# A change to a kernel

A Trainium2 kernel in raw Bass. Each change is traced through the code before it is run; then its result is given, and at the end why.

## The inputs

From the reference program:

~~~python
D_MODEL = 1024
BATCH = 1
SEQ = 512
DEPTH = 2
N_EVEN = (DEPTH + 1) // 2
N_ODD = DEPTH // 2
GDN_HEAD_DIM = 128
GDN_WIDTH = D_MODEL // 2
GDN_HEADS = GDN_WIDTH // GDN_HEAD_DIM
CONV_K = 4
CHUNK = 64
S5_WIDTH = D_MODEL - GDN_WIDTH
S5_GROUP = 16
S5_GROUPS = S5_WIDTH // S5_GROUP
S5_STATE = 64
SB_HEAD_DIM = 128
SB_HEADS = D_MODEL // SB_HEAD_DIM
QBLOCK = 128
FFN_HIDDEN = -(-8 * D_MODEL // (3 * 256)) * 256
EVEN_IN = 4 * GDN_WIDTH + 2 * GDN_HEADS + S5_WIDTH
NORM_EPS = 1e-6
kernel_name = "hybrid_gdn_s5_stickbreak_adaln"
~~~

The reference program's inputs, by name, type and shape:

~~~text
x: float32 [1, 512, 1024]
c: float32 [1, 1024]
ada_w: float32 [2, 1024, 6144]
ada_b: float32 [2, 6144]
norm_mix_w: float32 [2, 1024]
norm_ffn_w: float32 [2, 1024]
ffn_w_in: float32 [2, 1024, 5632]
ffn_w_out: float32 [2, 2816, 1024]
hy_w_in: float32 [1, 1024, 2568]
hy_conv_w: float32 [1, 4, 1536]
hy_a_log: float32 [1, 4]
hy_dt_bias: float32 [1, 4]
hy_head_norm_w: float32 [1, 128]
s5_lam_re: float32 [1, 32, 64]
s5_lam_im: float32 [1, 32, 64]
s5_log_dt: float32 [1, 32]
s5_b_re: float32 [1, 32, 64, 16]
s5_b_im: float32 [1, 32, 64, 16]
s5_c_re: float32 [1, 32, 16, 64]
s5_c_im: float32 [1, 32, 16, 64]
s5_d: float32 [1, 512]
s5_glu_w: float32 [1, 512, 512]
s5_glu_b: float32 [1, 512]
hy_w_out: float32 [1, 1024, 1024]
sb_w_in: float32 [1, 1024, 3072]
sb_w_out: float32 [1, 1024, 1024]
final_norm_w: float32 [1024]
~~~

## The kernel

This version passes the check below. Parts that the changes do not touch are left out, as marked.

~~~python
from contextlib import ExitStack
import numpy as np
import concourse.bass as bass
from concourse import mybir
F32 = mybir.dt.float32
F32R = mybir.dt.float32r
I32 = mybir.dt.int32
ALU = mybir.AluOpType
ACT = mybir.ActivationFunctionType
AX = mybir.AxisListType
P = 128
T = 512
D = 1024
KT = D // P
TT = T // P
F = 2816
W = 512
NH = 4
# ... lines 19 to 26 left out
B_U, B_QKV, B_Z, B_GLU, B_OUT0, B_FF0 = 0, 4, 16, 20, 24, 32
# ... lines 28 to 50 left out
def trunk(nc, x, c, ada_w, ada_b, norm_mix_w, norm_ffn_w, ffn_w_in, ffn_w_out, hy_w_in, hy_conv_w,
# ... lines 52 to 55 left out
    with ctx:
        base = -(-nc.sbuf_base // 64) * 64
        def at(name, offset, shape, dt=F32):
            return nc.alloc_sbuf_tensor_at(name, shape, dt, offset=base + round(offset * KB))
# ... lines 60 to 73 left out
        ada_first = [at(f"ada_first{g}", o, [P, 4, D]) for g, o in enumerate((48, 96, 138, 80))]
# ... lines 75 to 98 left out
        ys_hi, ys_lo = at("ys_hi", 154, [P, 4, T], F32R), at("ys_lo", 182, [P, 4, T], F32R)
        ada0_in = [at(f"ada0_in{s}", 178 + 4 * s, [P, 1024]) for s in range(2)]
        ada0_acc = [at("ada0_acc0", 186, [P, 1024]), at("ada0_acc1", 194.5, [P, 1024])]
        conv = at("conv", 96, [P, 3, NH, T])
        z_act = at("z_act", 170, [P, NH, T])
# ... lines 104 to 111 left out
        o_n, o_z = gdn("o_n", 120), at("o_z", 128, [P, NH, T])
        mo_hi, mo_lo = at("mo_hi", 72, [P, NH, T], F32R), at("mo_lo", 80, [P, NH, T], F32R)
        sb_qk = at("sb_qk", 144, [P, 2, 4, T])
# ... lines 115 to 120 stand in the diff
        ident_r, below_r = at("ident_r", 118, [P, P], F32R), at("below_r", 118.5, [P, P], F32R)
        out_tok = at("out_tok", 64, [P, TT, D])
        cursor = [190.0]
# ... lines 124 to 127 left out
        ident, ones, triu, tril, below = (small(n, [P, P])
                                          for n in ("ident", "ones", "triu", "tril", "below"))
        bd_lower = small("bd_lower", [P, P])
        level = [small(f"level{i}", [P, P]) for i in range(3)]
        tmp = [small(f"tmp{i}", [P, T]) for i in range(2)]
        S = at("S", 194.5, [P, NH, P])
        sq = small("sq", [P, T])
        skip = at("skip", 194.5, [GH, G, GH])
        sq_sum = small("sq_sum", [P, T])
        diag = small("diag", [P, TT, P])
        vec_a, vec_b = at("vec_a", 174.0, [96, P]), at("vec_b", 174.5, [93, P])
        ba_row = at("ba_row", 136, [8, T])
# ... lines 140 to 142 left out
        c_col, c_act = small("c_col", [P, 8]), small("c_act", [P, 8])
# ... lines 144 to 146 left out
        ba = small("ba", [P, TT, 8])
        beta, g_log, gc, gc_exp, k_fac, s_fac = (small(n, [P, TT, NH]) for n in (
            "beta", "g_log", "gc", "gc_exp", "k_fac", "s_fac"))
        g_t = [at(f"g_t{i}", 177.5 + 0.0625 * i, [P, TT, NH]) for i in range(2)]
# ... lines 151 to 154 left out
        bd_upper = small("bd_upper", [P, P])
        lam = at("lam", 184, [P, 12, PAIRS])
        q_pw = at("q_pw", 200.5, [P, 2, SC, PAIRS])
# ... lines 158 to 163 stand in the diff
        TAP_BANKS, W_BANKS = (1, 7, 4, 5), (5, 7, 4)
        CONV, NMIX, NFFN, NFIN, GLUB, HNW = 0, 48, 64, 80, 88, 92
        banks = ctx.enter_context(nc.psum_tensor("banks", [P, 8, T], F32))
        bank = [banks[:, i, :] for i in range(8)]
# ... lines 168 to 174 left out
        block_done, block_free = sem("block_done"), sem("block_free")
        x_in, vec_in, c_in, lam_in, bc_in, gdn_in = (sem(n) for n in (
# ... lines 177 to 179 left out
        vec_t, vec_ready, c_ready = sem("vectors_turned"), sem("vectors_ready"), sem("c_ready")
# ... lines 181 to 183 left out
        first_ld = [sem(f"ada_first{g}_loaded") for g in range(8)]
# ... lines 185 to 187 left out
        sq_zero, shift_sum = sem("square_sums_zeroed"), sem("shift_columns_summed")
        ada_used, mod_sum, mod_done = sem("ada_tiles_used"), sem("mod_summed"), sem("mod_ready")
        sq_done, sq_added, ss_done = sem("squares_ready"), sem("squares_added"), sem("mean_square_ready")
# ... lines 191 to 208 left out
        g_done, gc_sum, gc_diff, gates = (sem(n) for n in (
# ... lines 210 to 232 left out
        g_abs, g_ln, beta_done, o_red, oz_done, glu_hi = (sem(n) for n in (
# ... lines 234 to 260 left out
        def _(sp):
# ... lines 262 to 273 left out
            def ada0_tile(part, t):
                n = 8 * part + t
                if n >= 18:
                    sp.wait_ge(ada_used, n - 1)
                src = ada_w[0].rearrange("(p t) n -> p t n", t=8)[:, t, part * D:(part + 1) * D]
                sp.dma_start(ada0_in[n % 2][:, :], src).then_inc(ada0_ld[n % 2], 16)
# ... lines 280 to 284 left out
            for g in range(8):
                rows = ada_w[0].rearrange("(p t) n -> p t n", t=8)[:, 2 * (g % 4):2 * (g % 4) + 2, :]
                sp.dma_start(ada_first[g // 2][:, 2 * (g % 2):2 * (g % 2) + 2, :],
# ... lines 288 to 296 left out
            for t in range(4):
                sp.wait_ge(block_free, B_U + t + 1)
# ... lines 299 to 308 left out
            for t in range(8):
                ada0_tile(2, t)
                if t % 4 == 3:
# ... lines 312 to 324 stand in the diff
                for t in range(8):
                    ada0_tile(part, t)
            for i in range(SC):
# ... lines 328 to 383 left out
        def _(pe):
# ... lines 385 to 388 left out
            def gemm(b, s, j, rhs_hi, rhs_lo, k_tiles=KT, width=256, units=1, last_tile=None):
# ... lines 390 to 392 left out
                for k in range(k_tiles):
                    if last_tile is not None and k == k_tiles - 1:
                        pe.wait_ge(block_free, last_tile)
# ... lines 396 to 400 left out
            def four_blocks(slot, unit, rhs_hi, rhs_lo, k_tiles=KT, first=False):
                for s in range(2):
                    slot_ready(slot + s)
                    for j in range(2):
                        r = 2 * s + j
                        if not first:
                            pe.wait_ge(block_free, unit + r - 3)
                        gemm(r, s, j, rhs_hi, rhs_lo, k_tiles)
            def as_tiles_come(slot, unit, n, pair, halves_of):
                slot_ready(slot)
                if unit > 0:
                    for two in range(2):
                        pe.wait_ge(block_free, unit + two - 3)
# ... lines 414 to 421 left out
            def norm(n, mods=()):
                def mod_columns(part):
                    for k in range(KT):
                        last = pe.matmul(bank[3][:, 8 * part + k:8 * part + k + 1],
                                         ada1_acc[:, (part % 3) * D + k * P:(part % 3) * D + (k + 1) * P],
                                         ones[:, 0:1], start=True, stop=True)
                    return last
                pe.wait_ge(sq_added, 8 * (n + 1))
                for c_ in range(TT):
                    last = pe.matmul(bank[6][:, c_:c_ + 1], sq_sum[:, c_ * P:(c_ + 1) * P],
                                     ones[:, 0:1], start=True, stop=True)
                last.then_inc(ss_done, 1)
                if mods:
                    pe.wait_ge(ada_used, 64)
                    mod_columns(mods[0])
                pe.wait_ge(diag_done, n + 1)
                pe.matmul(bank[6][:, :], ones[:, :], diag[:, :, :].rearrange("p c i -> p (c i)"),
# ... lines 439 to 443 left out
            def mod_parts(part, accs, n_used, b=7):
                for n, acc in enumerate(accs):
                    pe.wait_ge(ada_used, n_used[n])
                    for k in range(KT):
                        m = 8 * (part + n) + k
                        last = pe.matmul(bank[b][:, m:m + 1], acc[:, k * P:(k + 1) * P], ones[:, 0:1],
                                         start=True, stop=True)
                last.then_inc(mod_sum, 1)
            pe.wait_ge(consts, 1)
            pe.wait_ge(dt_done, 1)
            for n in range(3):
                last = pe.transpose(bank[5][:, 16 * n:16 * n + 16], lam_raw[:, n, :], ident[0:16, 0:16])
            last.then_inc(lam_t, 1)
            def shift_tile(t):
                pe.wait_ge(first_ld[t // 2], 16)
                if t == 0:
                    pe.wait_ge(c_ready, 1)
# ... lines 461 to 470 stand in the diff
                    pe.wait_ge(x_done, k - 3)
                for t in range(TT):
                    last = pe.transpose(bank[k % 4][:, t * P:(t + 1) * P], x_tok[:, t, k * P:(k + 1) * P],
                                        ident[:, :])
                last.then_inc(x_t, 1)
                if k == 3:
                    shift_tile(0)
                    shift_tile(1)
            shift_tile(2)
            shift_tile(3)
            for k in range(KT):
# ... lines 482 to 484 left out
                    pe.wait_ge(xn_done, k - 3)
                for t in range(TT):
# ... lines 487 to 498 stand in the diff
            as_tiles_come(0, B_U, 0, (0, 1), lambda w_: w_[:, :].rearrange("p (k two m) -> p k two m", k=KT, two=2))
            pe.wait_ge(lam_exp, 1)
# ... lines 501 to 509 left out
            for part, b in enumerate((4, 6)):
                for q in range(4):
                    last = pe.transpose(bank[b][:, q * P:(q + 1) * P], c_raw[:, part, q, :], ident[:, :])
            last.then_inc(c_t, 1)
            def ba_turned():
                pe.wait_ge(c_done, 1)
                for t in range(TT):
                    last = pe.transpose(bank[6][:, 300 + 8 * t:308 + 8 * t], ba_row[:, t * P:(t + 1) * P],
                                        ident[0:8, 0:8])
# ... lines 519 to 522 left out
            def w_turned(first, n):
                pe.wait_ge(wt_done, 2)
                pe.wait_ge(ba_copied, 1)
                for q in range(first, first + n):
# ... lines 527 to 531 left out
                    for r in range(4):
                        i = 4 * (q % 4) + r
                        last = pe.transpose(bank[W_BANKS[q % 3]][:, r * P:(r + 1) * P],
                                            src[:, i, :, :].rearrange("p j h -> p (j h)"), ident[:, :])
                    last.then_inc(wt_t_done, 1)
            def blocks_then(slot, unit, then):
                for s in range(2):
                    slot_ready(slot + s)
                    for j in range(2):
                        r = 2 * s + j
                        pe.wait_ge(block_free, unit + r - 3)
                        gemm(r, s, j, hn_hi, hn_lo)
                        if r in then:
                            then[r]()
            blocks_then(2, B_QKV, {0: lambda: w_turned(0, 3), 1: after_second, 2: lambda: w_turned(6, 2)})
            pe.wait_ge(w_done, 8)
            pe.wait_ge(g_abs, 1)
# ... lines 549 to 559 left out
            def squares_summed(w_, heads):
                for hd in heads:
                    pe.wait_ge(qk_sq, NH * w_ + hd + 1)
                    for c_ in range(TT):
                        last = pe.matmul(bank[6 - w_][:, TT * hd + c_:TT * hd + c_ + 1],
                                         tmp_o[hd % 2][:, c_ * P:(c_ + 1) * P], ones[:, 0:1],
                                         start=True, stop=True)
                    last.then_inc(qk_sum, 1)
            def taps():
                pe.wait_ge(bb_done, 1)
                pe.wait_ge(v_done, 1)
                pe.wait_ge(g_abs, 1)
                pe.wait_ge(both_done, 1)
                pe.wait_ge(p_done, 4)
                pe.wait_ge(block_free, B_QKV + 6)
# ... lines 575 to 583 left out
            def gate_sums():
                pe.wait_ge(k_done, 4)
                pe.wait_ge(g_done, 1)
# ... lines 587 to 599 stand in the diff
            def product(name, hd, f, n=TT):
                q, b, _ = gp(name, hd)
                if q >= 4:
# ... lines 603 to 606 left out
            def turn(name, hd, src):
                product(name, hd, lambda o, c_: pe.transpose(o, src[:, hd, c_, :], ident[:, :]))
# ... lines 609 to 656 left out
                pe.wait_ge(x0_done, hd + 1)
                mul("x1", hd, DbT, X)
            for hd in range(NH):
# ... lines 660 to 667 stand in the diff
                mul("x2", hd, DaT, X)
# ... lines 669 to 674 stand in the diff
                mul("x3", hd, DbT, X)
            pe.wait_ge(ys_done, 1)
            pe.wait_ge(mod_done, 3)
# ... lines 678 to 702 left out
            for c_ in range(TT):
                for hd in range(NH):
                    if c_ == 0:
# ... lines 706 to 710 left out
                        pe.wait_ge(block_free, B_OUT0)
# ... lines 712 to 766 left out
            def ffn(layer, slot, unit, n):
                for half, n_f in enumerate(HALVES):
                    def hidden_blocks(i, s):
                        slot_ready(slot + 2 * i + s)
                        for two in range(2):
                            r = 2 * s + two
                            pe.wait_ge(block_free, unit + 4 * i + r - 3)
# ... lines 774 to 794 left out
                    if layer == 1 and half == 1:
                        for m in range(KT):
                            s = m % 4
                            slot_ready(slot + m)
                            pe.wait_ge(block_free, unit + 2 * m - 3)
# ... lines 800 to 804 left out
                    with pe.Fori(0, 2) as i:
                        for s in range(4):
                            slot_ready(slot + 4 * i + s)
                            pe.wait_ge(block_free, unit + 8 * i + 2 * s - 3)
# ... lines 809 to 814 left out
            def project(p_, m):
# ... lines 816 to 819 left out
                pe.wait_ge(block_free, unit - 1)
# ... lines 821 to 837 left out
            def scores(hd):
                if hd % 2 == 0:
                    pe.wait_ge(block_free, B_SB + 3 * hd + 6)
# ... lines 841 to 873 left out
            def first_heads(m):
# ... lines 875 to 877 left out
                pe.wait_ge(block_free, B_OUT1 + m - 1)
# ... lines 879 to 942 left out
            pe.wait_ge(sq_added, 8 * 4 + KT - 1)
            sum_squares(sq_sum, 7).then_inc(ss_done, 1)
            to_tokens(KT - 1)
            pe.wait_ge(sq_done, 8 * 4)
            sum_squares(sq, 6).then_inc(ss_done, 1)
        @block.scalar
        def _(act):
            count = [0]
            def step(ins):
                count[0] += 1
                ins.then_inc(act_step, 1)
                act.wait_ge(act_step, count[0])
# ... lines 955 to 965 left out
            act.dma_start(vec_a[:, :], ada_b.rearrange("l (k p) -> (l k) p", p=P)).then_inc(vec_in, 16)
            act.dma_start(vec_b[NMIX:NMIX + 16, :], norm_mix_w.rearrange("l (k p) -> (l k) p", p=P))\
               .then_inc(vec_in, 16)
            act.dma_start(vec_b[NFFN:NFFN + 16, :], norm_ffn_w.rearrange("l (k p) -> (l k) p", p=P))\
               .then_inc(vec_in, 16)
            act.wait_ge(lam_in, 48)
            act.activation(lam_raw[:, 2, :].rearrange("i (two p) -> i two p", two=2),
                           lam_raw[:, 3, 0:2].unsqueeze(2).to_broadcast([16, 2, GP]), ACT.Exp).then_inc(dt_done, 1)
            act.dma_start(vec_b[NFIN:NFIN + 8, :], final_norm_w.rearrange("(k p) -> k p", p=P))\
               .then_inc(vec_in, 16)
            act.dma_start(vec_b[GLUB:GLUB + 4, :], s5_glu_b[0].rearrange("(k p) -> k p", p=P))\
               .then_inc(vec_in, 16)
            act.dma_start(vec_b[HNW:HNW + 1, :], hy_head_norm_w).then_inc(vec_in, 16)
            act.dma_start(vec_b[CONV:CONV + 48, :], hy_conv_w[0].rearrange("j (b p) -> (j b) p", p=P))\
               .then_inc(vec_in, 16)
            act.wait_ge(c_in, 16)
            act.activation(c_act[:, :], c_col[:, :], ACT.Silu).then_inc(c_ready, 1)
# ... lines 983 to 996 left out
            act.activation(rstd[:, :], ss[:, :], ACT.Sqrt, bias=EPS_C, scale=1.0 / D).then_inc(sd_done, 1)
# ... lines 998 to 1005 left out
            for t in range(TT):
                act.activation(x_tok[:, t, :], x_tok[:, t, :], ACT.Copy, scale=rstd[:, t:t + 1]).then_inc(xn_tok, 1)
# ... lines 1008 to 1014 left out
            def hi(n, s, width=2048, first=False):
                act.wait_ge(raw_in[s], raw_value(n))
                if not first:
                    act.wait_ge(block_done, 2 * (n - 1))
                act.activation(whi[s][:, 0:width], raw[s][:, 0:width], ACT.Copy).then_inc(hi_done, 1)
# ... lines 1020 to 1025 left out
            def norm_hi(n, shift, tiles=range(KT)):
                for k in tiles:
                    act.wait_ge(h_scaled, 8 * n + k + 1)
                    act.activation(hn_hi[:, k, :], tmp[k % 2][:, :], ACT.Identity,
                                   bias=mod[:, shift + k:shift + k + 1]).then_inc(hi_norm, 1)
# ... lines 1031 to 1033 left out
            def square(value, n, m, i=None):
                at_ = m if i is None else m + 4 * i
                act.wait_ge(block_free, value)
                act.wait_ge(sq_added, 8 * n + at_)
                act.activation(sq[:, :], h[:, at_, :], ACT.Square).then_inc(sq_done, 1)
            act.wait_ge(h_scaled, 1)
            for k in range(KT):
                act.activation(hn_hi[:, k, :], x_n[:, k, :], ACT.Identity, bias=mod[:, k:k + 1],
                               scale=n_scale[:, k:k + 1]).then_inc(hi_norm, 1)
# ... lines 1043 to 1046 left out
            act.activation(neg_a[:, :], neg_a[:, :], ACT.Exp).then_inc(neg_a_done, 1)
            for r in range(4):
                act.wait_ge(block_done, B_U + r + 1)
                act.activation(u_perm[:, r, :, :], perm(bank[r]), ACT.Copy).then_inc(block_free, 1)
# ... lines 1051 to 1054 left out
            def squares(n):
# ... lines 1056 to 1059 left out
                act.activation(tmp_o[hd % 2][:, :], conv[:, w_, hd, :], ACT.Square).then_inc(qk_sq, 1)
            def qkv(i):
                def tap(r):
                    act.wait_ge(block_done, B_QKV + 4 * i + r + 1)
                    if i == 0 and r == 0:
                        act.wait_ge(u_out, 64)
                    w3 = vb[:, CONV + 36 + r + 4 * i:CONV + 37 + r + 4 * i]
                    act.activation(conv[:, i, r, :], bank[r], ACT.Identity, scale=w3).then_inc(conv_tap, 1)
                def silu(r):
                    act.wait_ge(block_free, B_QKV + 4 * i + r + 1)
                    act.activation(conv[:, i, r, :], conv[:, i, r, :], ACT.Silu).then_inc(silu_done, 1)
                def squares_of_last(r):
                    if i > 0:
                        squares(4 * (i - 1) + r)
                        squares(4 * (i - 1) + r + 1)
                tap(0)
                if i == 0:
                    w_copied(0, 3)
                tap(1)
                squares_of_last(0)
                silu(0)
                hi_at(4, i, 2, 0)
                if i == 0:
                    w_copied(3, 3)
                tap(2)
                silu(1)
                if i == 0:
                    w_copied(6, 2)
                tap(3)
                squares_of_last(2)
                silu(2)
                hi_at(5, i, 2, 1)
                silu(3)
# ... lines 1093 to 1098 left out
            qkv(0)
            for q in range(4):
                act.wait_ge(p_sum, q + 1)
                dst = (s_re, s_im)[q // 2]
# ... lines 1103 to 1112 stand in the diff
                for par in range(2):
# ... lines 1114 to 1125 stand in the diff
                q, b, _ = gp(name, hd)
                act.wait_ge(gdn_done, q + 1)
                act.activation(dst[:, hd, :, :], bank[b].rearrange("p (c i) -> p c i", c=TT), func)\
                   .then_inc(drained[q % 4], 1)
            def drain_scaled(name, hd, dst, scale):
                q, b, _ = gp(name, hd)
                act.wait_ge(gdn_done, q + 1)
                for c_ in range(TT):
                    last = act.activation(dst[:, hd, c_, :], bank[b][:, c_ * P:(c_ + 1) * P], ACT.Copy,
                                          scale=scale[:, hd, c_:c_ + 1])
                last.then_inc(drained[q % 4], 1)
            for hd in range(NH):
                act.wait_ge(dec_raw, hd + 1)
                act.activation(dec[:, hd, :, :], dec[:, hd, :, :], ACT.Exp).then_inc(dec_exp, 1)
                drain("gr", hd, qdT, ACT.Exp)
# ... lines 1141 to 1143 left out
            for r in range(4):
                act.wait_ge(block_done, B_Z + 4)
                act.activation(z_act[:, r, :], bank[r], ACT.Silu).then_inc(block_free, 1)
            hi(10, 0, 1024)
            hi(11, 1, 1024)
# ... lines 1149 to 1164 left out
            for r in range(4):
# ... lines 1166 to 1168 left out
                act.activation(tmp[r % 2][:, :], bank[r], ACT.Sigmoid,
                               bias=vb[:, GLUB + r:GLUB + r + 1]).then_inc(block_free, 1)
# ... lines 1171 to 1180 left out
            for hd in range(NH):
# ... lines 1182 to 1184 left out
                act.activation(tmp_o[hd % 2][:, :], bank[hd], ACT.Square).then_inc(o_sq_done, 1)
            act.wait_ge(o_eps, 1)
            act.activation(o_rn[:, :, :], o_ss[:, :, :], ACT.Sqrt).then_inc(o_root, 1)
# ... lines 1188 to 1197 left out
            def ffn(layer, slot, unit, n):
                act.preload_act_table(ACT.Silu)
                hidden = FT * layer
                for half, n_f in enumerate(HALVES):
                    with act.Fori(0, n_f // 2) as i:
                        for s in range(2):
                            m = hidden + 2 * i + s
                            act.wait_ge(block_done, unit + 4 * i + 2 * s + 1)
                            act.activation(tmp[0][:, :], bank[2 * s], ACT.Silu).then_inc(gate_act, 1)
# ... lines 1207 to 1235 left out
            def projected(p_, m):
# ... lines 1237 to 1239 left out
                if kind < 2:
                    act.activation(sb_qk[:, kind, n + j, :], bank[b], ACT.Copy,
                                   scale=float(P) ** -0.5 if kind == 0 else 1.0).then_inc(block_free, 1)
                else:
                    act.activation(sb_v[:, 2 * j:2 * j + 2, n:n + 2, :],
                                   bank[7 - j].rearrange("p (t h d) -> p t h d", t=2, h=2), ACT.Copy)\
                       .then_inc(block_free, 1)
# ... lines 1247 to 1250 left out
            def scores(hd):
# ... lines 1252 to 1256 left out
                act.activation(e_b[:, :], e_b[:, :], ACT.Exp).then_inc(sbe, 1)
                act.wait_ge(sbe, hd + 1)
                act.activation(e_b[:, :], e_b[:, :], ACT.Ln, bias=ONE_C).then_inc(sb_spe, 1)
# ... lines 1260 to 1264 left out
            def weights_of(hd):
                act.wait_ge(sb_w, hd + 1)
                act.activation(w_b[:, :], w_b[:, :], ACT.Exp).then_inc(sb_p, 1)
# ... lines 1268 to 1296 left out
            hi(68, 0, 1536)
            softplus_hi(7)
            weights_of(6)
            hi(69, 1, 1536)
            weights_of(7)
# ... lines 1302 to 1317 stand in the diff
            act.activation(rstd[:, :], ss[:, :], ACT.Sqrt, bias=EPS_C, scale=1.0 / D).then_inc(sd_done, 1)
            act.wait_ge(fin_rstd, 1)
            act.activation(out_tok[:, 3, :], out_tok[:, 3, :], ACT.Copy, scale=rstd[:, 3:4]).then_inc(tok_act, 1)
        @block.vector
        def _(dve):
            count = [0]
            def step(ins):
                count[0] += 1
                ins.then_inc(dve_step, 1)
                dve.wait_ge(dve_step, count[0])
            TTO, TS, STT = dve.tensor_tensor, dve.tensor_scalar, dve.scalar_tensor_tensor
            MUL, ADD, SUB, MAX, MIN = ALU.mult, ALU.add, ALU.subtract, ALU.max, ALU.min
# ... lines 1330 to 1335 left out
            step(TS(L(2), L(2), -87.0, 87.0, MAX, MIN))
            step(TS(L(4), L(2), 1.0 / float(np.log(2)), ROUND, MUL, ADD))
            step(TS(L(4), L(4), ROUND, None, SUB))
            step(STT(L(5), L(4), -LN2_1, L(2), MUL, ADD))
            step(STT(L(5), L(4), -LN2_2, L(5), MUL, ADD))
            step(TS(L(6), L(5), 1.0 / 7, 1.0, MUL, ADD))
            for n in range(6, 0, -1):
                step(STT(L(6), L(6), 1.0 / n, L(5), MUL, MUL))
                step(TS(L(6), L(6), 1.0, None, ADD))
            step(TS(L(7).bitcast(I32), L(4), 127.0, 8388608.0, ADD, MUL))
            step(TTO(L(6), L(6), L(7), MUL))
            step(TS(L(4), L(3), 1.0 / TWO_PI, ROUND, MUL, ADD))
            step(TS(L(4), L(4), ROUND, None, SUB))
# ... lines 1349 to 1351 left out
            step(TS(L(8), L(5), -PI_BELOW, PI_BELOW, MAX, MIN))
            step(TS(L(7), L(5), float(np.pi / 2), None, ADD))
            step(TS(L(9), L(7), PI_BELOW, TWO_PI, ALU.is_gt, MUL))
            step(TTO(L(7), L(7), L(9), SUB))
            TS(L(7), L(7), -PI_BELOW, PI_BELOW, MAX, MIN).then_inc(lam_exp, 1)
            step(TTO(L(9), L(0), L(0), MUL))
            step(TTO(L(4), L(1), L(1), MUL))
            step(TTO(L(9), L(9), L(4), ADD))
            step(dve.reciprocal(L(9), L(9)))
# ... lines 1361 to 1367 stand in the diff
                if n < 16:
                    dve.wait_ge(first_ld[n // 2], 16)
                    src = ada_first[n // 4][:, n % 4, :]
# ... lines 1371 to 1378 stand in the diff
                        .then_inc(ada_used, 1)
            def mod_parts(n, part, parts=2):
                dve.wait_ge(mod_sum, n + 1)
                c_ = slice(8 * part, 8 * (part + parts))
                b = 3 if n in (2, 4) else 7
                TTO(mod[:, c_], bank[b][:, c_], ada_bias[:, c_], ADD).then_inc(mod_done, 1)
            def add_square(n, k):
                dve.wait_ge(sq_done if n else x_done, (8 * (n - 1) + k + 1) if n else k + 1)
                TTO(sq_sum[:, :], sq_sum[:, :], sq[:, :], ADD).then_inc(sq_added, 1)
            def lo(n, s, width=2048):
                dve.wait_ge(hi_done, n + 1)
                TTO(wlo[s][:, 0:width], raw[s][:, 0:width], whi[s][:, 0:width].bitcast(F32), SUB)\
                    .then_inc(lo_done, 1)
            def lo_half(n, half):
                dve.wait_ge(hi_done, n + 1)
                s, c_ = n % 2, slice(1024 * half, 1024 * half + 1024)
                return TTO(wlo[s][:, c_], raw[s][:, c_], whi[s][:, c_].bitcast(F32), SUB)
            def norm_diag(n):
                dve.wait_ge(sd_done, n + 1)
                step(dve.reciprocal(rstd[:, :], rstd[:, :]))
                TTO(diag[:, :, :], ident[:, :].unsqueeze(1).to_broadcast([P, TT, P]), bc(rstd[:, :], P), MUL)\
                    .then_inc(diag_done, 1)
            def norm_apply(n, scale_w, shift, slot=None):
# ... lines 1402 to 1412 left out
                def rest(k):
                    dve.wait_ge(hi_norm, 8 * n + k + 1)
                    STT(hn_lo[:, k, :], tmp[k % 2][:, :], mod[:, shift + k:shift + k + 1],
                        hn_hi[:, k, :].bitcast(F32), ADD, SUB).then_inc(hn_done, 1)
# ... lines 1417 to 1443 left out
            for src, by, dst, n in ((1, 1, 2, 1), (1, 2, 3, 2), (1, 4, 5, 4)):
# ... lines 1445 to 1451 left out
                step(TTO(dr, dr, t0, SUB))
# ... lines 1453 to 1465 left out
            step(TTO(bb_re[:, :, :], bb_re[:, :, :], t0, SUB))
# ... lines 1467 to 1472 left out
            def w_rows(part, half):
                a_, b_, dst, op = ((pr, pi, wt_re, SUB), (pi, pr, wt_im, ADD))[part]
                ii = slice(8 * half, 8 * half + 8)
                def b4(x_):
                    return x_[:, ii, :].unsqueeze(2).to_broadcast([P, 8, SC, GH])
                def p4(x_):
                    return x_[:, ii, :].unsqueeze(3).to_broadcast([P, 8, SC, GH])
                d_ = dst[:, ii, :, :]
                t_ = wt_t[:, :].rearrange("p (i j h) -> p i j h", i=8, j=SC)
                if part and not half:
                    dve.wait_ge(wt_done, 1)
                step(TTO(t_, b4(bb_im), p4(b_), MUL))
                step(TTO(d_, b4(bb_re), p4(a_), MUL))
                last = TTO(d_, d_, t_, op)
                if half:
# ... lines 1488 to 1494 stand in the diff
            dve.tensor_copy(ada_bias[:, :], bank[7][:, 96:192])
            dve.tensor_copy(vb[:, :], bank[7][:, 192:285]).then_inc(vec_ready, 1)
            for t in range(4, 8):
                ada0_tile(1, t)
            dve.wait_ge(shift_sum, 1)
            lo(0, 0)
# ... lines 1501 to 1506 left out
            for k in range(KT):
                if k >= 2:
                    dve.wait_ge(hn_done, k - 1)
                TS(tmp[k % 2][:, :], x_n[:, k, :], n_scale[:, k:k + 1], mod[:, k:k + 1], MUL, ADD)\
                    .then_inc(h_scaled, 1)
                dve.wait_ge(hi_norm, k + 1)
                dve.wait_ge(h_scaled, k + 1)
                TTO(hn_lo[:, k, :], tmp[k % 2][:, :], hn_hi[:, k, :].bitcast(F32), SUB).then_inc(hn_done, 1)
# ... lines 1515 to 1520 stand in the diff
            lo(2, 0)
            lo(3, 1)
# ... lines 1523 to 1539 left out
            def conv_block(i, r):
                dve.wait_ge(conv_tap, 4 * i + r + 1)
                for s in range(1, 4):
                    w_ = CONV + 12 * (3 - s) + 4 * i + r
                    d_ = conv[:, i, r, s:T]
                    last = STT(d_, bank[r][:, 0:T - s], vb[:, w_:w_ + 1], d_, MUL, ADD)
                    if s < 3:
                        step(last)
                last.then_inc(block_free, 1)
                if r == 1:
                    lo(4 + 2 * i, 0)
                if r == 3:
                    lo(5 + 2 * i, 1)
# ... lines 1553 to 1560 left out
            step(dve.tensor_copy(ba[:, :, :], bank[6][:, 300:332].rearrange("p (c n) -> p c n", c=TT)))
            dve.wait_ge(gdn_in, 32)
            dve.wait_ge(neg_a_done, 1)
            a4 = ba[:, :, NH:2 * NH]
            step(TTO(a4, a4, dt_b[:, :].unsqueeze(1).to_broadcast([P, TT, NH]), ADD))
            step(TS(g_t[0][:, :, :], a4, -1.0, None, MUL))
            TTO(g_t[0][:, :, :], g_t[0][:, :, :], a4, MAX).then_inc(g_abs, 1)
# ... lines 1568 to 1582 left out
            for t in range(2):
                ada0_tile(2, t)
            conv_block(1, 2)
# ... lines 1586 to 1602 stand in the diff
            step(TTO(skip[:, :, :], skip[:, :, :], ident[0:GH, 0:GH].unsqueeze(1).to_broadcast([GH, G, GH]), MUL))
            TTO(m_in[0:GH, :, 0:GH], m_in[0:GH, :, 0:GH], skip[:, :, :], ADD).then_inc(skip_done, 1)
            dve.wait_ge(skip_done, 1)
            for r in range(1, 4):
# ... lines 1607 to 1612 stand in the diff
            dve.wait_ge(qk_sum, 2 * NH)
            TS(q_eps[:, :, :].rearrange("p h c -> p (h c)"), bank[6][:, 0:16], EPS, P * EPS, ADD, MUL)\
                .then_inc(q_cols, 1)
            step(TS(k_root[:, :, :].rearrange("p h c -> p (h c)"), bank[5][:, 0:16], EPS, None, ADD))
            step(dve.reciprocal(k_gain[:, :, :], k_root[:, :, :]))
            dve.wait_ge(beta_done, 1)
            step(TTO(k_gain[:, :, :], k_gain[:, :, :], beta[:, :, :].rearrange("p c h -> p h c"), MUL))
            TS(k_minus[:, :, :], k_gain[:, :, :], -1.0, None, MUL).then_inc(k_cols, 1)
            for t in range(4):
                ada0_tile(4, t)
# ... lines 1623 to 1628 left out
            for hd in range(NH):
                src, _ = product("gr", hd)
                for c_ in range(TT):
                    last = TS(dec[:, hd, c_, :], src[:, c_, :], gc[:, c_, hd:hd + 1], 0.0, SUB, MIN)
# ... lines 1633 to 1636 left out
            for t in range(4, 6):
                ada0_tile(4, t)
# ... lines 1639 to 1649 left out
            for t in range(6, 8):
                ada0_tile(4, t)
            for hd in range(NH):
                wait_drained(dve, "gr", hd)
# ... lines 1654 to 1660 stand in the diff
            for hd in range(NH):
                src, free = product("l", hd)
                TTO(Da[:, hd, :, :], src, bd_lower[:, :].unsqueeze(1).to_broadcast([P, TT, P]), MUL)\
                    .then_inc(free, 1)
                wait_drained(dve, "l", hd)
                TTO(X[:, hd, :, :], ident[:, :].unsqueeze(1).to_broadcast([P, TT, P]), Da[:, hd, :, :], SUB)\
                    .then_inc(x0_done, 1)
            def onto(name, dst, op):
# ... lines 1669 to 1680 stand in the diff
            TTO(ys_lo[:, :, :], y_s5[:, :, :, :].rearrange("p k j c -> p k (j c)"),
                ys_hi[:, :, :].bitcast(F32), SUB).then_inc(ys_done, 1)
            onto("x3", X, ADD)
            for r in range(4):
                dve.wait_ge(block_free, B_GLU + r + 1)
                TTO(y_s5[:, r, :, :], y_s5[:, r, :, :], tmp[r % 2][:, :].rearrange("p (j c) -> p j c", j=SC),
                    MUL).then_inc(glu_mul, 1)
            for lv in range(3):
# ... lines 1689 to 1692 left out
                if lv == 0:
                    for r in range(4):
                        dve.wait_ge(glu_hi, r + 1)
                        TTO(perm(ys_lo[:, r, :]), y_s5[:, r, :, :], perm(ys_hi[:, r, :].bitcast(F32)), SUB)\
                            .then_inc(mix_s5, 1)
                if lv < 2:
                    onto(f"xc{lv}", X, SUB)
                onto(f"xtc{lv}", XT, SUB)
                if lv < 2:
                    lo(12 + lv, lv)
# ... lines 1703 to 1732 left out
            for hd in range(NH):
                dve.wait_ge(mo_hi_done, hd + 1)
                TTO(mo_lo[:, hd, :], o_z[:, hd, :], mo_hi[:, hd, :].bitcast(F32), SUB).then_inc(mo_done, 1)
            def residual(value, b, gate, m, units=1):
                dve.wait_ge(block_done, value)
                STT(h[:, m, :], bank[b], mod[:, bass.ds(gate + m, 1)], h[:, m, :], MUL, ADD)\
                    .then_inc(block_free, units)
# ... lines 1740 to 1747 left out
            def ffn(layer, slot, unit, n, gate):
                hidden = FT * layer
                for half, n_f in enumerate(HALVES):
# ... lines 1751 to 1754 left out
                    def hidden_tiles(i, with_ada):
                        for s in range(2):
# ... lines 1757 to 1759 left out
                            dve.wait_ge(block_free, unit + 4 * i + 2 * s)
# ... lines 1761 to 1763 left out
                            TTO(ff_lo[:, 2 * i + s, :], tmp[1][:, :], ff_hi[:, 2 * i + s, :].bitcast(F32), SUB)\
                                .then_inc(block_free, 2)
                            if with_ada:
                                dve.wait_ge(ada1_ld[s], 64 * half + 16 * i)
                                dve.wait_ge(ada_used, 46 + 8 * half + s + 2 * i)
                                STT(ada1_acc[:, :], ada1_in[s][:, :], c_act[:, bass.ds(i * 2 + (s - 2), 1)],
                                    ada1_acc[:, :], MUL, ADD).then_inc(ada_used, 1)
# ... lines 1771 to 1780 left out
                    else:
                        for m in range(KT):
                            residual(unit + 2 * m + 2, m % 4, gate, m, units=2)
                            if final:
                                if m >= 2:
                                    dve.wait_ge(fin_t, m - 1)
                                dve.wait_ge(block_free, unit + 2 * m + 2)
# ... lines 1788 to 1806 left out
            def softplus_lo(hd):
                dve.wait_ge(sb_hi, hd + 1)
                TTO(sp_lo[:, :], e_b[:, :], sp_hi[:, :].bitcast(F32), SUB).then_inc(sb_lo, 1)
            def exponents(hd):
# ... lines 1811 to 1813 left out
                TTO(w_b[:, :], zb[hd % 2][:, :], flat[:, 3 * T:3 * T + 1280], SUB).then_inc(sb_w, 1)
            def out_lo(hd):
                dve.wait_ge(sbo_hi, hd + 1)
                TTO(ff_lo[:, hd, :], bank[hd % 2], ff_hi[:, hd, :].bitcast(F32), SUB).then_inc(sbo_done, 1)
            def next_lo(p_, kind):
                if p_ < 4:
                    n = 56 + 3 * p_ + kind
                    lo(n, n % 2)
# ... lines 1822 to 1843 left out
            lo(68, 0, 1536)
# ... lines 1845 to 1847 left out
            lo(69, 1, 1536)
            exponents(7)
            first_heads(4)
            out_lo(6)
# ... lines 1852 to 1859 stand in the diff
                    dve.wait_ge(block_done, B_OUT1 + 8 + (m + 1) // 2)
                last = STT(h[:, m, :], bank[(m, 13 - m)[m >= 6]], mod[:, 64 + m:65 + m], h[:, m, :], MUL, ADD)
                if m < 2:
# ... lines 1863 to 1871 stand in the diff
            step(dve.tensor_copy(ss[:, :], bank[7][:, 0:TT]))
            dve.wait_ge(ss_done, 6)
# ... lines 1874 to 1878 left out
            for t in range(3):
                TS(out_tok[:, t, :], out_tok[:, t, :], rstd[:, t:t + 1], None, MUL).then_inc(tok_dve, 1)
        @block.gpsimd
        def _(pool):
            count = [0]
            def step(ins):
                count[0] += 1
                ins.then_inc(pool_step, 1)
                pool.wait_ge(pool_step, count[0])
            MUL, ADD, SUB = ALU.mult, ALU.add, ALU.subtract
# ... lines 1889 to 1892 left out
            pool.memset(ONE_C, 1.0)
            pool.memset(sq_sum[:, 0:KT], 0.0).then_inc(sq_zero, 1)
            pool.memset(ones[:, :], 1.0)
            step(pool.memset(ident[:, :], 0.0))
            select(ident[:, :], [[-1, P]], 0, 1, ALU.not_equal, 1.0).then_inc(consts, 1)
# ... lines 1898 to 1932 left out
            pool.wait_ge(shift_sum, 1)
# ... lines 1934 to 2003 left out
            for half in range(2):
                with pool.Fori(1, 5) as i:
                    for s in range(2):
                        pool.wait_ge(ada_used, 45 + 8 * half + s + 2 * i)
# ... lines 2008 to 2029 left out
~~~

## The check

Each version is built for the chip and then run in the instruction-level simulator with its race detector on. The run must end, and the outputs must be finite and agree with the reference within bounds. A version can fail by a data race, a semaphore race, a deadlock, NaN or inf, wrong values, a read of memory that it has not written, or a refusal by the build. The simulator fills memory that was never written with NaN and refuses most reads of bytes that still belong to an earlier tile.

## Change 1, to the kernel above

~~~diff
--- before.py
+++ after.py
@@ -115,6 +115,7 @@
         sb_v = at("sb_v", 160, [P, TT, 4, P])
         zb = [at("zb0", 168, [P, 1280]), at("zb1", 136, [P, 1280])]
         e_b = at("e_b", 173, [P, 1280])
+        sq_b = at("sq_b", 173, [P, T])
         sp_hi, sp_lo = at("sp_hi", 178, [P, 1280], F32R), at("sp_lo", 183, [P, 1280], F32R)
         w_b = at("w_b", 112, [P, 1280])
         ones_r, tril_r = at("ones_r", 117, [P, P], F32R), at("tril_r", 117.5, [P, P], F32R)
@@ -158,6 +159,7 @@
         g_tq = at("g_tq", 176.0, [P, 4, PAIRS])
         bb_t = at("bb_t", 175.0, [P, PAIRS, GH])
         both_re, both_im = at("both_re", 112, [P, PAIRS, 48]), at("both_im", 115, [P, PAIRS, 48])
+        sq_two = [sq, sq_b]
         tmp_o = [sq, diag[:, :, :].rearrange("p c i -> p (c i)")]
         assert base + cursor[0] * KB <= nc.sbuf_usable_end, cursor
         EPS_C, ONE_C = cst[:, 0:1], cst[:, 1:2]
@@ -312,13 +314,14 @@
                     load_slot(8 + t // 4, t // 4, cols(w, 256 * (6 + t // 4))(t // 4))
             for t in range(2):
                 ada0_tile(3, t)
+            for t in range(2, 7):
+                ada0_tile(3, t)
             sp.wait_ge(k_done, 8)
             sp.wait_ge(skip_done, 1)
             for j in range(1, SC):
                 sp.dma_start(m_in[j * GH:(j + 1) * GH, :, j * GH:P],
                              m_in[0:GH, :, 0:P - j * GH]).then_inc(m_done, 16)
-            for t in range(2, 8):
-                ada0_tile(3, t)
+            ada0_tile(3, 7)
             for s in range(2):
                 load_slot(10 + s, s, cols(s5_glu_w[0], 256 * s, k=4)(s))
             for part in range(4, 6):
@@ -461,10 +464,8 @@
                     pe.wait_ge(sq_zero, 1)
                     pe.matmul(bank[4][:, 0:KT], ones[:, :], sq_sum[:, 0:KT], start=True, stop=False)
                 for k in range(KT):
-                    last = pe.matmul(bank[4][:, k:k + 1], ada_first[t // 4][:, t % 4, k * P:(k + 1) * P],
-                                     c_act[:, t:t + 1], start=False, stop=t == 7 and k == KT - 1)
-                if t == 7:
-                    last.then_inc(shift_sum, 1)
+                    pe.matmul(bank[4][:, k:k + 1], ada_first[t // 4][:, t % 4, k * P:(k + 1) * P],
+                              c_act[:, t:t + 1], start=False, stop=False)
             pe.wait_ge(x_in, 16 * TT)
             for k in range(KT):
                 if k >= 4:
@@ -487,12 +488,14 @@
                     last = pe.transpose(bank[k % 4][:, t * P:(t + 1) * P], x_tok[:, t, k * P:(k + 1) * P],
                                         ident[:, :])
                 last.then_inc(xn_t, 1)
-            for t in range(4, 8):
-                shift_tile(t)
-                if t == 5:
-                    pe.wait_ge(vec_in, 16 * 7)
-                    pe.transpose(bank[7][:, 96:192], vec_a[:, :], ident[0:96, 0:96])
-                    pe.transpose(bank[7][:, 192:285], vec_b[:, :], ident[0:93, 0:93]).then_inc(vec_t, 1)
+            pe.wait_ge(vec_in, 16 * 7)
+            pe.transpose(bank[7][:, 96:192], vec_a[:, :], ident[0:96, 0:96])
+            pe.transpose(bank[7][:, 192:285], vec_b[:, :], ident[0:93, 0:93]).then_inc(vec_t, 1)
+            pe.wait_ge(ada_used, 8)
+            for k in range(KT):
+                last = pe.matmul(bank[4][:, k:k + 1], ada0_acc[0][:, k * P:(k + 1) * P], ones[:, 0:1],
+                                 start=False, stop=k == KT - 1)
+            last.then_inc(shift_sum, 1)
             pe.wait_ge(vec_ready, 1)
             mod_parts(1, ada0_acc[1:2], (16,))
             pe.wait_ge(xn_done, KT)
@@ -587,13 +590,13 @@
                 gl = g_log[:, :, :].rearrange("p c h -> p (c h)")
                 pe.matmul(bank[7][:, 340:356], triu[:, :], gl, start=True, stop=True)
                 pe.matmul(bank[7][:, 356:372], ones[:, :], gl, start=True, stop=True).then_inc(gc_sum, 1)
-            def after_first():
-                squares_summed(0, (2, 3))
+            def after_third():
+                squares_summed(1, (0, 1))
                 gate_sums()
             blocks_then(4, B_QKV + 4, {2: lambda: squares_summed(0, (0, 1))})
             taps()
             pe.wait_ge(k_done, 2)
-            blocks_then(6, B_QKV + 8, {0: after_first, 2: lambda: squares_summed(1, (0, 1))})
+            blocks_then(6, B_QKV + 8, {0: lambda: squares_summed(0, (2, 3)), 2: after_third})
             pe.wait_ge(gc_diff, 1)
             blocks_then(8, B_Z, {0: lambda: squares_summed(1, (2, 3)),
                                  2: lambda: mod_parts(2, ada0_acc, (24, 32))})
@@ -660,8 +663,6 @@
                 wait_drained(pe, "d2", hd)
                 mul("d4", hd, DbT, Db)
                 mul("d4t", hd, Db, DbT)
-            pe.wait_ge(block_free, B_Z + 4)
-            mod_parts(4, ada0_acc, (40, 48), 3)
             for hd in range(NH):
                 wait_drained(pe, "d4t", hd)
                 wait_drained(pe, "x1", hd)
@@ -669,6 +670,8 @@
             for hd in range(NH):
                 wait_drained(pe, "d4", hd)
                 mul("d8t", hd, Da, DaT)
+            pe.wait_ge(block_free, B_Z + 4)
+            mod_parts(4, ada0_acc, (40, 48), 3)
             for hd in range(NH):
                 wait_drained(pe, "d8t", hd)
                 wait_drained(pe, "x2", hd)
@@ -1103,10 +1106,6 @@
                 act.activation(dst[:, 8 * (q % 2):8 * (q % 2) + 8, :],
                                bank[4 + q].rearrange("p (i c) -> p i c", c=NC), ACT.Copy).then_inc(p_done, 1)
             qkv(1)
-            act.wait_ge(g_abs, 1)
-            step(act.activation(g_t[0][:, :, :], g_t[0][:, :, :], ACT.Exp, scale=-1.0))
-            act.activation(g_t[0][:, :, :], g_t[0][:, :, :], ACT.Ln, bias=ONE_C).then_inc(g_ln, 1)
-            act.activation(beta[:, :, :], ba[:, :, 0:NH], ACT.Sigmoid).then_inc(beta_done, 1)
             act.wait_ge(m_zero, 1)
             for q, b in enumerate(TAP_BANKS):
                 act.wait_ge(k_sum, q + 1)
@@ -1114,12 +1113,16 @@
                     rows = slice(32 * par, 32 * par + GH)
                     act.activation(m_pair[0:GH, 4 * q:4 * q + 4, par, :],
                                    bank[b][rows, :].rearrange("p (g m) -> p g m", g=4), ACT.Copy).then_inc(k_done, 1)
+            act.wait_ge(g_abs, 1)
+            step(act.activation(g_t[0][:, :, :], g_t[0][:, :, :], ACT.Exp, scale=-1.0))
+            act.activation(g_t[0][:, :, :], g_t[0][:, :, :], ACT.Ln, bias=ONE_C).then_inc(g_ln, 1)
+            act.activation(beta[:, :, :], ba[:, :, 0:NH], ACT.Sigmoid).then_inc(beta_done, 1)
+            act.preload_act_table(ACT.Silu)
+            qkv(2)
             act.wait_ge(gc_diff, 1)
             act.activation(gc_exp[:, :, :], gc[:, :, :], ACT.Exp)
             act.activation(k_fac[:, :, :], k_fac[:, :, :], ACT.Exp)
             act.activation(s_fac[:, :, :], s_fac[:, :, :], ACT.Exp).then_inc(gates, 1)
-            act.preload_act_table(ACT.Silu)
-            qkv(2)
             act.wait_ge(k_cols, 1)
             act.activation(k_root[:, :, :], k_root[:, :, :], ACT.Sqrt).then_inc(k_root_done, 1)
             def drain(name, hd, dst, func=ACT.Copy):
@@ -1302,16 +1305,19 @@
             out_hi(6)
             hi(70, 0, 1024)
             out_hi(7)
+            act.preload_act_table(ACT.Sqrt)
             hi(71, 1, 1024)
             for m in range(KT):
                 if m < 2:
                     act.wait_ge(out_added, m + 1)
                 else:
                     act.wait_ge(block_free, B_OUT1 + 6 + m - 1)
-                act.wait_ge(sq_added, 8 * 3 + m)
-                act.activation(sq[:, :], h[:, m, :], ACT.Square).then_inc(sq_done, 1)
-                if m % 4 == 3:
-                    hi(72 + m // 4, m // 4)
+                act.wait_ge(sq_added, 8 * 3 + max(m - 1, 0))
+                act.activation(sq_two[m % 2][:, :], h[:, m, :], ACT.Square).then_inc(sq_done, 1)
+                if m == 4:
+                    hi(72, 0)
+                if m == 6:
+                    hi(73, 1)
             norm(3, 72)
             ffn(1, 72, B_FF1, 3)
             act.wait_ge(fin_ss, 1)
@@ -1361,7 +1367,7 @@
             def ada0_tile(part, t):
                 n = 8 * part + t
                 acc = ada0_acc[part % 2]
-                if n == 8:
+                if n == 4:
                     dve.wait_ge(c_ready, 1)
                 if t == 0 and part % 2 == 0 and part > 0:
                     dve.wait_ge(mod_sum, part // 2)
@@ -1371,8 +1377,8 @@
                 else:
                     dve.wait_ge(ada0_ld[n % 2], 16 * (n // 2 - 7))
                     src = ada0_in[n % 2][:, :]
-                if t == 0:
-                    TS(acc[:, :], src, c_act[:, t:t + 1], None, MUL).then_inc(ada_used, 9 if n == 8 else 1)
+                if t == 0 or n == 4:
+                    TS(acc[:, :], src, c_act[:, t:t + 1], None, MUL).then_inc(ada_used, 5 if n == 4 else 1)
                 else:
                     dve.wait_ge(ada_used, n)
                     STT(acc[:, :], src, c_act[:, t:t + 1], acc[:, :], MUL, ADD)\
@@ -1488,7 +1494,8 @@
                     last.then_inc(wt_done, 1)
                 else:
                     step(last)
-            w_rows(0, 0)
+            for t in range(4, 8):
+                ada0_tile(0, t)
             for t in range(4):
                 ada0_tile(1, t)
             dve.wait_ge(vec_t, 1)
@@ -1515,6 +1522,7 @@
             dve.wait_ge(ba_split, 1)
             TTO(w_ba_lo[:, :, :], w_ba[:, :, :], w_ba_hi[:, :, :].bitcast(F32), SUB).then_inc(ba_split, 1)
             lo(1, 1)
+            w_rows(0, 0)
             w_rows(0, 1)
             w_rows(1, 0)
             w_rows(1, 1)
@@ -1586,17 +1594,12 @@
             for t in range(2, 4):
                 ada0_tile(2, t)
             conv_block(1, 3)
+            for t in range(4, 8):
+                ada0_tile(2, t)
             dve.wait_ge(g_ln, 1)
             step(STT(g_t[1][:, :, :], a4, 0.0, g_t[0][:, :, :], MAX, ADD))
             STT(g_log[:, :, :], g_t[1][:, :, :], -1.0,
                 neg_a[:, :].unsqueeze(1).to_broadcast([P, TT, NH]), MUL, MUL).then_inc(g_done, 1)
-            for t in range(4, 8):
-                ada0_tile(2, t)
-            dve.wait_ge(gc_sum, 1)
-            step(dve.tensor_copy(gc[:, :, :], bank[7][:, 340:356].rearrange("p (c n) -> p c n", c=TT)))
-            dve.tensor_copy(s_fac[:, :, :], bank[7][:, 356:372].rearrange("p (c n) -> p c n", c=TT))
-            TTO(k_fac[:, :, :], bank[7][:, 356:372].rearrange("p (c n) -> p c n", c=TT), gc[:, :, :], SUB)\
-                .then_inc(gc_diff, 1)
             conv_block(2, 0)
             dve.wait_ge(skip_in, 16)
             dve.wait_ge(k_done, 8)
@@ -1607,6 +1610,11 @@
                 for t in range(2):
                     ada0_tile(3, 2 * (r - 1) + t)
                 conv_block(2, r)
+            dve.wait_ge(gc_sum, 1)
+            step(dve.tensor_copy(gc[:, :, :], bank[7][:, 340:356].rearrange("p (c n) -> p c n", c=TT)))
+            dve.tensor_copy(s_fac[:, :, :], bank[7][:, 356:372].rearrange("p (c n) -> p c n", c=TT))
+            TTO(k_fac[:, :, :], bank[7][:, 356:372].rearrange("p (c n) -> p c n", c=TT), gc[:, :, :], SUB)\
+                .then_inc(gc_diff, 1)
             for t in range(6, 8):
                 ada0_tile(3, t)
             mod_parts(1, 2)
@@ -1654,7 +1662,7 @@
                 TTO(qdT[:, hd, :, :], qdT[:, hd, :, :], cq[:, hd, :, :], MUL).then_inc(qd_done, 1)
             lo(10, 0, 1024)
             lo(11, 1, 1024)
-            for t in range(4):
+            for t in range(2):
                 ada0_tile(5, t)
             dve.wait_ge(scan_done, 1)
             dve.memset(sq_sum[:, :], 0.0).then_inc(sq_added, 8)
@@ -1669,12 +1677,16 @@
                 for hd in range(NH):
                     src, free = product(name, hd)
                     TTO(dst[:, hd, :, :], dst[:, hd, :, :], src, op).then_inc(free, 1)
-            for t in range(4, 8):
+            for t in range(2, 4):
                 ada0_tile(5, t)
             onto("x1", X, ADD)
+            for t in range(4, 6):
+                ada0_tile(5, t)
             for hd in range(NH):
                 src, free = product("d4t", hd)
                 dve.tensor_copy(DaT[:, hd, :, :], src).then_inc(free, 1)
+            for t in range(6, 8):
+                ada0_tile(5, t)
             onto("x2", X, ADD)
             mod_parts(2, 4)
             dve.wait_ge(ys_hi_done, 1)
@@ -1852,8 +1864,13 @@
             first_heads(5)
             lo(70, 0, 1024)
             out_lo(7)
-            lo(71, 1, 1024)
+            def added(m):
+                dve.wait_ge(sq_done, 8 * 2 + m + 1)
+                dve.wait_ge(sq_added, 8 * 3 + m)
+                TTO(sq_sum[:, :], sq_sum[:, :], sq_two[m % 2][:, :], ADD).then_inc(sq_added, 1)
             for m in range(KT):
+                if m == 2:
+                    lo(71, 1, 1024)
                 if m % 2 == 0:
                     dve.wait_ge(out_done, m // 2 + 1)
                 else:
@@ -1863,9 +1880,10 @@
                     last.then_inc(out_added, 1)
                 else:
                     last.then_inc(block_free, 1)
-                add_square(3, m)
-                if m == 3:
-                    lo(72, 0)
+                if m > 0:
+                    added(m - 1)
+            added(KT - 1)
+            lo(72, 0)
             norm(3, NFFN + 8, 72, 73)
             ffn(1, 72, B_FF1, 3, 88)
             dve.wait_ge(ss_done, 5)
~~~

### Trace

1. Hunks, in order.
 - `sq_b` at 173 and `sq_two` are new names.
 - SP issues ada0 tiles (3,2..6) before `k_done`/`skip_done` and the `m_in` copies.
 - PE runs `shift_tile` only for 0..3. The vec transposes into bank 7 follow the `xn_t` loop at once. Bank 4 then receives `ada0_acc[0]` times `ones` after `ada_used` 8.
 - `gate_sums` moves from after block 0 to after block 2 of the third QKV group.
 - PE `mod_parts(4,…,3)` (bank 3) moves behind d8t.
 - ACT moves the gate activations behind the tap drains, and the gc exponents behind `qkv(2)`.
 - ACT's last squares alternate buffers, and `hi(72)`/`hi(73)` move.
 - DVE `ada0_tile` counts from n = 4, tiles (0,4..7) are new, and `w_rows(0,0)`, the gc block, the part 5 tiles and `lo(71)`/`lo(72)` move. `added(m)` is new.

2. New part 0 tiles. For n = 4, `dve.wait_ge(c_ready, 1)`, then `first_ld[2]`, source `ada_first[1][:, 0, :]`. Loads g = 2,3 fill `ada_first[1]` with rows 4..7, so the source matches. `TS` adds 5 to `ada_used`, giving 5. n = 5 waits 5 and gives 6; n = 6 gives 7; n = 7 gives 8. n = 8 is a `TS` with increment 1, giving 9, the value the old increment of 9 gave. All later waits (16, `n - 1` from 17 up, 24/32, 40/48 and 45+ among them) therefore keep their meaning.

3. Is the shift value the same? Old: for each t the sum over partitions of `ada_first[t]·c_act[:, t]`. New: tiles 0..3 that way, then the partition sum of an accumulator already scaled by `c_act[:, t]`. The sums agree. Bank 4 was opened by one `start=True` matmul over columns 0..7, and all others accumulate, so the bits stay set. The `ada_used` 8 wait covers all four DVE writes before PE reads. The operands are fp32 in SBUF, which is legal for both engines.

4. Can `ada0_acc[0]` be overwritten before PE reads it? Part 2 starts with `dve.wait_ge(mod_sum, 1)`, incremented by PE's `mod_parts(1,…)`, issued after the bank 4 matmuls. The Trainium skill's TensorE page states that matmuls complete in program order. That closes it.
 The buffer covers 186..190 KB and is now written earlier than before. Of the printed allocations there, `lam` ends at 184.75 (taking 16 pairs), and `ys_lo` and `sp_lo` are much later. The other allocations are left out, so no fault can be drawn from them.

5. Startup cycle? PE waits `vec_in`, gives `vec_t`, then waits `ada_used` 8. DVE makes 8 before waiting `vec_t`, and later waits `shift_sum`. PE's wait for `vec_ready` comes after `shift_sum`. No cycle appears.

6. `w_rows(0,0)` now runs after `lo(1,1)`. It reads rows 0:8 of `pr`, `pi`, `bb_re`, `bb_im`; `w_rows(1,0)` already read those same rows at the late place. Its steps precede `w_rows(0,1)`, whose `wt_done` still marks part 0. PE's `wait_ge(wt_done, 2)` covers it.

7. SP and part 3. Tile (3,6) is n = 30 and waits `ada_used` 29, so (3,4) must be consumed, which happens in DVE's loop at r = 3. Does DVE need `m_in` copies before that? It waits `k_done` 8, `skip_in` and its own `skip_done`, and `conv_block(2,r)` needs only taps and weights already issued by SP. Tile (3,7) waits 30, reached by (3,5). The `m_in` copies keep both their waits.

8. Gates. ACT's `g_ln` now follows `k_sum` 1..4. PE `taps()` needs `block_free` B_QKV+6, `g_abs`, `p_done`: all come before DVE blocks on `g_ln`. DVE then gives `g_done`. PE's third group: block 0, squares (0; 2,3) needing `qk_sq` 4 from `qkv(1)`; blocks 1, 2; squares (1; 0,1) needing `qk_sq` 6, from `qkv(2)` after tap 1; then `g_done`. None needs block 3.
 ACT's squares 6 and 7 come after tap(3), hence after block 3, and by then `qk_sum` has 6. DVE waits `gc_sum` after `conv_block(2,3)`, and PE waits `gc_diff` only after block 3, so this closes. Bank 7 columns 340:372 stay untouched because only block 3 (bank 3) is issued in between; `k_done` 4 still guards the bank 7 tap drain. Bank 5 sums follow `qk_sq` 5, which ACT raises behind its tap drains and the `step` in that queue.

9. Moved consumers: `gates` is later but ahead of `k_cols` on ACT. DVE's `q_cols` and `k_cols` wait `qk_sum` 8 and `beta_done`, and neither needs `gates` in the printed lines. `z_act` (170..178) covers `g_t` at 177.5, but z is written after B_Z+4, which PE issues after `gc_diff`.

10. Part 5. DVE order: tiles 0,1; "l"; 2,3; x1; 4,5; d4t copies; 6,7; x2; `mod_parts(2, 4)`. PE order: x2, d8t, then `ada_used` 40/48, then x3. DVE reaches 48 after the d4t copies alone; x2 is already issued, so d8t can obtain freed banks. `mod_sum` 3 then meets DVE's wait, and `mod_done` 3 precedes the GLU blocks that reuse bank 3. `ys_lo` overlaps `ada0_acc[0]` but is written after DVE's `mod_sum` wait.
 SP's n = 47 waits `ada_used` 46, now behind x1, so its later `SC` loop starts later. The consumers are left out; the printed y-side waits for `ys_hi_done` and `ys_done` are behind x2.

11. End squares. `sq_b` takes 173..175 KB, inside `e_b` (173..178). `e_b` ends with `softplus_lo(7)` and the hi split; ACT's `weights_of(7)` waited `sb_w` 8, raised after DVE's chain for head 7, before any square. `zb0` ends exactly at 173.
 m = 0 and 1 wait `sq_added` 24. m = 2 waits 25, so `added(0)` has read `sq`. m = 7 waits 30, so `added(5)` has read `sq_b`. `added(m)` waits `sq_done` 17+m and `sq_added` 24+m, the last reaching 32 for PE's norm.

12. Does m = 0 need slot 71, whose `lo(71)` now comes at m = 2? `hi(n)` waits `block_done` 2(n−1), two blocks per slot. DVE expects B_OUT1+9, +10, +11, +12 at m = 1, 3, 5, 7. Two of these per slot put m 0..3 in slot 70 and m 4..7 in slot 71. `lo(71)` at m = 2 is thus early enough. `hi(71)` stands before ACT's loop.

13. `hi(72)` after m = 4 waits for slot 70's end; `hi(73)` after m = 6 waits for block m = 7. DVE's m = 7 residual needs no ACT square beyond m = 5, and `added(6)` needs m = 6, issued before `hi(73)`. PE's block 7 therefore cannot wait on ACT's m = 7. `lo(72)` then `lo(73)` keep the count order.

14. No printed line yields a failure. The riskiest new access is the early write of `ada0_acc[0]`, ordered to its reader by `pe.wait_ge(ada_used, 8)` and to reuse by `mod_sum`. Residual doubt lies in unseen allocations at 186..190 KB and the SP `SC` loop. The forecast is a pass.

Verdict before the run: it passes the check (chance of passing: 77 in 100).

### Result

The version passed the check.

## Why change 1 passed

A near version failed with a data race:

~~~text
RaceCondition: Single-core race (core 0)
READ(sq_sum_157) without proper synchronization with prior op WRITE(sq_sum_157) which is DVE instruction #647, but this READ is only synchronized with DVE instructions through #646.
Prior Instruction I-8530 : DVE TensorTensor wait:S[squares_ready]>=17 out=[dt.float32@sq_sum_157_set:[[512, 128], [1, 512]]] in=[dt.float32@sq_sum_157_set:[[512, 128], [1, 512]], dt.float32@sq_155_set:[[512, 128], [1, 512]]] op=AluOpType.add  update:S[squares_added]++1
[cut]
~~~

From that version to this one:

~~~diff
--- before.py
+++ after.py
@@ -1867,4 +1867,5 @@
             def added(m):
                 dve.wait_ge(sq_done, 8 * 2 + m + 1)
+                dve.wait_ge(sq_added, 8 * 3 + m)
                 TTO(sq_sum[:, :], sq_sum[:, :], sq_two[m % 2][:, :], ADD).then_inc(sq_added, 1)
             for m in range(KT):
~~~

The riskiest spot is the running sum in `added(m)`: each call reads and rewrites `sq_sum` on DVE. With one buffer, `act.wait_ge(sq_added, 8 * 3 + m)` made square m wait for add m−1, so `sq_done` carried that order to the next add. With `sq_two`, the square waits only for `8 * 3 + max(m - 1, 0)`. Square 1 waits 24, which holds before `added(0)`, so `sq_done` 18 says nothing about `added(0)`.

The line `dve.wait_ge(sq_added, 8 * 3 + m)` restores the order: `added(1)` waits 25, `added(7)` waits 31.

The near version lacks only that line. Its message names the write of `sq_sum` by I-8530, which waits `squares_ready` at 17: that is `added(0)`. The unordered reader is not named; it is likely `added(1)`, since its waits reach only instructions before that write (#646).

The deciding rule follows from the message and the one-line repair together: for the race detector, DVE queue order alone does not order a read behind an earlier DVE write. The Trainium skill's VectorE page agrees that the DRAIN does not make this safe, though it found one intervening DVE op enough in its cases. In the near version `lo(71, 1, 1024)` and a residual stand between adds 0 and 1, and nothing stands between adds 6 and 7; a chip effect is not run.

The trace in hindsight. The forecast was right. Step 11 decided it, but in part: it lists "`added(m)` waits `sq_done` 17+m and `sq_added` 24+m" and recounts correctly, yet uses them only for the final 32; its buffer-reuse argument rests on ACT's `sq_added` waits. It never asks whether the ACT run-ahead breaks the read-after-write on `sq_sum`, the real risk. Step 4 (owners of 186..190 KB) and step 10 (the `SC` loop) rest on left-out lines, and step 12 guesses the slot layout; the pass settles all three for the simulator.

To carry over. When a second scratch buffer lets a producer run one step ahead of an accumulating DVE op, check whether the old producer wait also ordered successive adds into the accumulator, and that a semaphore wait now does.
